# A change to a kernel

A Trainium2 kernel in raw Bass. Each change is traced through the code before it is run; then its result is given, and at the end why.

## The inputs

From the reference program:

~~~python
D_MODEL = 1024
BATCH = 1
SEQ = 512
DEPTH = 1
DEC_BATCH = 8
DEC_SEQ = 4
PAST_LEN = 4096
PAGE_SIZE = 128
H_RET = 4
DK_RET = D_MODEL // H_RET
DV_RET = 2 * DK_RET
D_RET_QK = H_RET * DK_RET
D_RET_V = H_RET * DV_RET
RET_CHUNK = 128
ROPE_BASE = 10000.0
GN_EPS = 1e-5
D_RNN = 1536
RNN_BLOCK = 128
N_RNN_BLOCKS = D_RNN // RNN_BLOCK
CONV_W = 4
LRU_C = 8.0
D_FF = -(-8 * D_MODEL // (3 * 256)) * 256
RMS_EPS = 1e-6
IN_WIDTHS = (D_RET_QK, D_RET_QK, D_RET_V, D_RET_V, D_RNN, D_RNN)
N_IN = sum(IN_WIDTHS)
SPLITS = tuple(int(s) for s in np.cumsum(IN_WIDTHS)[:-1])
kernel_name = "retnet_rglru_parallel_gated_decoder_step"
~~~

The reference program's inputs, by name, type and shape:

~~~text
x_prompt: float32 [1, 512, 1024]
x_sample: float32 [8, 4, 1024]
state_ret: float32 [1, 8, 4, 256, 512]
state_rnn_h: float32 [1, 8, 1536]
state_rnn_conv: float32 [1, 8, 3, 1536]
c_prompt: float32 [1, 1024]
c_sample: float32 [8, 1024]
w_ada: float32 [1, 1024, 6144]
b_ada: float32 [1, 6144]
norm_pre_mix: float32 [1, 1024]
norm_post_mix: float32 [1, 1024]
norm_pre_ffn: float32 [1, 1024]
norm_post_ffn: float32 [1, 1024]
w_in: float32 [1, 1024, 9216]
ret_gn_w: float32 [1, 2048]
w_br_ret: float32 [1, 2048, 1024]
conv_w: float32 [1, 4, 1536]
conv_b: float32 [1, 1536]
w_rg_a: float32 [1, 12, 128, 128]
b_rg_a: float32 [1, 1536]
w_rg_x: float32 [1, 12, 128, 128]
b_rg_x: float32 [1, 1536]
lru_param: float32 [1, 1536]
w_br_rnn: float32 [1, 1536, 1024]
w_mgate: float32 [1, 1024, 2048]
b_mgate: float32 [1, 2048]
w_out: float32 [1, 1024, 1024]
w_ffn_in: float32 [1, 1024, 5632]
w_ffn_out: float32 [1, 2816, 1024]
~~~

## The kernel

This version passes the check below. Parts that the changes do not touch are left out, as marked.

~~~python
from contextlib import ExitStack
import math
import numpy as np
import concourse.bass as bass
from concourse import mybir
ALU = mybir.AluOpType
ACT = mybir.ActivationFunctionType
F32 = mybir.dt.float32
F32R = mybir.dt.float32r
P = 128
D = 1024
KD = D // P
SEQ = 512
NB = 8
TS = 4
NS = NB * TS
T = SEQ + NS
HALF = T // 2
NSEQ = 1 + NB
PAST = 4096
H = 4
DK = 256
DV = 512
DR = 1536
NR = DR // P
# ... lines 26 to 28 left out
ET = DV // P
# ... lines 30 to 40 left out
CON = {}
# ... lines 42 to 49 left out
ADA_RING = 3
RING = 3
AHEAD = 2
COLS = 1024
ADA_CHUNK = 512
ADA_CHUNKS = 6 * D // ADA_CHUNK
ADA_PARTS = 4
ADA_START = 4
START_SLABS = ADA_START * ADA_PARTS
def gamma(h):
    return float(np.float32(1.0) - np.float32(2.0) ** np.float32(-5.0 - h))
class Plan:
    def __init__(self):
        self.slabs = []
        self.slab = {}
        self.tile = {}
        self.place = []
        self.kinds = {}
        self.steps = 0
        self.slab_end = {}
        self.tile_end = {}
        self.bank = {}
# ... lines 72 to 74 left out
    def add_slab(self, key, cols):
        self.slab[key] = len(self.slabs)
        kind = "ada" if key[0] == "ad" else "raw"
# ... lines 78 to 88 left out
    def whole(self, key, parts, kt):
        self.add_tile(key)
        for i in range(parts):
# ... lines 92 to 94 left out
        self.bank[key] = (b, self.uses[b])
        self.uses[b] += 1
    def use_pair(self, key, p):
        self.pair[key] = (p, self.pair_uses[p])
        self.pair_uses[p] += 1
# ... lines 100 to 102 left out
def retention_units(h):
    after = {("v", 0): [], ("v", 1): ["tv0"], ("v", 2): ["tv1"], ("v", 3): ["tv2"], ("k", 0): ["tv3", "tvs"],
             ("q", 0): ["tk"]}
    if h:
        after[("v", 0)].append("mean")
        after[("v", 2)].append("var")
        after.update({("br", 1): ["b0"], ("br", 3): ["sc", "b1"], ("br", 5): ["b2"], ("br", 7): ["o01", "b3"],
                      ("g", 0): ["b4", "o23", "b5"], ("g", 1): ["fs", "b6"], ("g", 2): ["b7"], ("g", 3): ["os"]})
    else:
        after.update({("g", 0): ["b0", "sc", "b1"], ("g", 1): ["o01", "b2", "o2", "b3"],
                      ("g", 2): ["o3", "b4", "fs", "b5"], ("g", 3): ["b6", "b7", "os"]})
    return after
# ... lines 115 to 121 left out
BN_PARTS = (NR // 2, NR // 2)
def later_slabs(name, m):
    first = START_SLABS + 2 * (m + (KD if name == "bn" else 0))
    return first, first + 1
def make_plan():
    pl = Plan()
    ring = [0]
    def bank(key):
        pl.use_bank(key, 4 + ring[0] % 3)
# ... lines 131 to 141 stand in the diff
        pl.add_tile(("br", h, m))
        pl.step(("br", h, m // 2, "w"), ("br", h, m))
    def mean(h):
        for half in range(2):
            bank(("mu", h, half))
    def var(h):
        for half in range(2):
# ... lines 149 to 175 left out
    for j in range(START_SLABS):
        chunk_slab(j)
    for n in range(NR):
        pl.whole(("xr", n), 1, [KD])
        if n:
            pl.use_pair(("r", n - 1), 2)
            pl.use_pair(("i", n - 1), 3)
        pl.whole(("gr", n), 1, [KD])
    pl.use_pair(("r", NR - 1), 2)
    pl.use_pair(("i", NR - 1), 3)
    for name, parts in (("gb", GB_PARTS), ("bn", BN_PARTS)):
# ... lines 187 to 192 left out
    for h in range(H):
        after = retention_units(h)
# ... lines 195 to 223 left out
def slab_source(w, key):
    kind = key[0]
    if kind == "ad":
        return w["w_ada"][key[1], key[3]]
    if kind in ("xr", "gr"):
# ... lines 229 to 233 left out
    if kind in "qkvg":
# ... lines 235 to 239 left out
    if kind == "wo":
        return w["w_out"][key[1]]
    if kind in ("fg", "fu"):
        return w["w_fin"][key[1], 0 if kind == "fg" else 1]
    off = sum(FO_PARTS[:key[3]]) * P
    return w["w_fo"][key[1], :, off:off + FO_PARTS[key[3]] * P]
def hybrid_layer_kernel(nc, w, out):
    pl = make_plan()
    def val(table, key):
        at, n = table[key]
        return slice(at, at + n)
    with ExitStack() as top:
        def sem(name):
            return top.enter_context(nc.semaphore(name))
        def sb(ctx, name, shape, dt=F32):
            return ctx.enter_context(nc.sbuf_tensor(name, shape, dt))
        ps = top.enter_context(nc.psum_tensor("ps", [P, 8, 512], F32))
# ... lines 257 to 263 left out
        mod = sb(top, "mod", [P, 48, NSEQ])
        scale1 = sb(top, "scale1", [P, KD, NSEQ])
        scale2 = sb(top, "scale2", [P, KD, NSEQ])
        gate1 = sb(top, "gate1", [P, KD, NSEQ])
        gate2 = sb(top, "gate2", [P, KD, NSEQ])
        eps_rms = sb(top, "eps_rms", [P, 1])
        eps_gn = sb(top, "eps_gn", [P, 1])
        c4 = sb(top, "c4", [P, NR])
        c2n = sb(top, "c2n", [P, NR])
        csil = sb(top, "csil", [P, KD, NSEQ])
        c_st = sb(top, "c_st", [P, KD, 2 * NSEQ], F32R)
        start = ExitStack()
        x_in = sb(start, "x_in", [P, KD, T])
        sq_in = sb(start, "sq_in", [P, 2, T])
        rs_in = sb(start, "rs_in", [P, T])
        tiny = sb(start, "tiny", [P, 6, 16])
        ada_raw = sb(start, "ada_raw", [P, START_SLABS, COLS])
        ada_row0 = sb(start, "ada_row0", [2 * NSEQ, 2, ADA_CHUNK])
        start.close()
# ... lines 283 to 289 stand in the diff
        y_hi = sb(rnn, "y_hi", [P, NR, T], F32R)
        y_lo = sb(rnn, "y_lo", [P, NR, T], F32R)
        xp = sb(rnn, "xp", [P, 2, 3 + SEQ])
        xs = sb(rnn, "xs", [P, 2, NB, 3 + TS])
        xc = sb(rnn, "xc", [P, 2, T])
        gr = sb(rnn, "gr", [P, 2, T])
        gelu_t = sb(rnn, "gelu_t", [P, T])
        gelu = sb(rnn, "gelu", [P, 2, T])
        rr = sb(rnn, "rr", [P, T])
        ii = sb(rnn, "ii", [P, 2, T])
        uu = sb(rnn, "uu", [P, 2, T])
        su = sb(rnn, "su", [P, 2, T])
        ee = sb(rnn, "ee", [P, 2, T])
        bb = sb(rnn, "bb", [P, T])
        hs = sb(rnn, "hs", [P, T])
        h0a = sb(rnn, "h0a", [P, NB])
        rnn.close()
# ... lines 307 to 348 left out
        vec_in, con_in, x_loaded, rg_in = sem("vec_in"), sem("con_in"), sem("x_loaded"), sem("rg_in")
        ada_in = [sem(f"ada_in{i}") for i in range(START_SLABS)]
        late_in = [sem(f"late_in{i}") for i in range(ADA_RING)]
        raw_in = [sem(f"raw_in{i}") for i in range(RAW)]
        cosin_in, dec_in, xres_in = sem("cosin_in"), sem("dec_in"), sem("xres_in")
        s_loaded = [sem(f"s_loaded{i}") for i in range(STATES)]
        stored = sem("stored")
        s_stored = [sem(f"s_stored{i}") for i in range(STATES)]
        s_hi_ready, s_lo_ready, crossed = sem("s_hi_ready"), sem("s_lo_ready"), sem("crossed")
        f_stored = [sem(f"f_stored{i}") for i in range(2)]
        hi_ready, lo_ready = sem("hi_ready"), sem("lo_ready")
        multiplied = sem("multiplied")
        taken = [sem(f"taken{i}") for i in range(2)]
        bank_full = {b: sem(f"bank_full{b}") for b in (4, 5, 6, 7)}
        bank_free = {b: sem(f"bank_free{b}") for b in (4, 5, 6, 7)}
# ... lines 364 to 369 stand in the diff
                                                                        "norm_summed"))
        rs_ready, x_scaled = sem("rs_ready"), sem("x_scaled")
        samples_ready = sem("samples_ready")
        x1_pool, y_pool = sem("x1_pool"), sem("y_pool")
        modulated, h_hi_ready, h_ready = sem("modulated"), sem("h_hi_ready"), sem("h_ready")
        sig_c, lru_e = sem("sig_c"), sem("lru_e")
        eps_ready, z_ready, c4_ready = sem("eps_ready"), sem("z_ready"), sem("c4_ready")
        hist_ready, tails_saved = sem("hist_ready"), sem("tails_saved")
        xc_ready, u_ready, e_ready, su_ready = sem("xc_ready"), sem("u_ready"), sem("e_ready"), sem("su_ready")
        gelu_arg, gelu_sig, gelu_ready, ix_ready = (sem(n) for n in ("gelu_arg", "gelu_sig", "gelu_ready", "ix_ready"))
        scanned, last_saved, y_ready = sem("scanned"), sem("last_saved"), sem("y_ready")
        q_ready, k_ready, qc_ready = sem("q_ready"), sem("k_ready"), sem("qc_ready")
        k3_ready, v3_ready = sem("k3_ready"), sem("v3_ready")
        vst_ready, kst_ready = sem("vst_ready"), sem("kst_ready")
        r_ready = sem("r_ready")
        mixed, mix_hi_ready, mix_ready, x1_ready = (sem(n) for n in ("mixed", "mix_hi_ready", "mix_ready", "x1_ready"))
        a_ready, y_done = sem("a_ready"), sem("y_done")
        def vcol(name, i, n=1):
            a = VEC[name][0] + i
            return vec[:, a:a + n]
# ... lines 390 to 395 left out
        def out_tile(key):
            p = pl.tile[key] % 2
            return ps[:, 2 * p:2 * p + 2, 0:HALF]
        def samples(ap):
            return ap[:, SEQ:T].rearrange("p (b t) -> p b t", t=TS)
        def wait_tile(eng, key):
            eng.wait_ge(multiplied, pl.tile_end[key])
        def took(key):
            return taken[pl.tile[key] % 2], pl.tile[key] // 2 + 1
        def wait_took(eng, key):
            eng.wait_ge(*took(key))
        def wait_full(eng, key):
            b, u = pl.bank[key]
            eng.wait_ge(bank_full[b], u + 1)
# ... lines 410 to 412 left out
        def wait_freed(eng, key):
            eng.wait_ge(*freed(key))
        def wait_pair(eng, key):
            p, u = pl.pair[key]
            eng.wait_ge(pair_full[p], u + 1)
        def pair_freed(key):
            p, u = pl.pair[key]
            return pair_free[p], u + 1
        def states_stored(eng):
            for i in range(STATES):
                eng.wait_ge(s_stored[i], 16 * len(range(i, H * NB, STATES)))
            for i in range(2):
                eng.wait_ge(f_stored[i], 16 * H)
        def gate_a(m):
            return work[:, (2, 3, 6, 7, 0, 1, 4, 5)[m], :]
        def square_of(k):
            return work[:, (4, 5, 0, 1)[k], :]
        def raw_slab(i):
            kind, n = pl.place[i]
# ... lines 432 to 442 stand in the diff
        def rnn_memory_free(eng):
# ... lines 444 to 450 stand in the diff
            def done(self, ins, signal=None, value=None, wait=True):
                signal = self.step if signal is None else signal
                ins.then_inc(signal, 1)
                if value is None:
                    value = self.count[id(signal)] = self.count.get(id(signal), 0) + 1
                if wait:
                    self.eng.wait_ge(signal, value)
        block = top.enter_context(nc.Block())
        @block.sync
        def _(sp):
            nxt = [0]
            def load_to(s):
                while nxt[0] <= s and nxt[0] < len(pl.slabs):
                    i = nxt[0]
                    key, cols = pl.slabs[i]
                    place, loaded, _, last = raw_slab(i)
                    if last is not None:
                        sp.wait_ge(lo_ready, last + 1)
                    sp.dma_start(place[:, 0:cols], slab_source(w, key)).then_inc(loaded, 16)
                    nxt[0] += 1
            sp.dma_start(vec[:], w["vec"]).then_inc(vec_in, 16)
            sp.dma_start(x_in[:], w["x"]).then_inc(x_loaded, 16)
            sp.dma_start(con[:], w["con"]).then_inc(con_in, 16)
# ... lines 474 to 480 stand in the diff
            load_to(pl.slab[("v", 0, 1, "w", 0)])
            rnn_memory_free(sp)
            sp.dma_start(cosin[:], w["cosin"]).then_inc(cosin_in, 16)
            for h in range(H):
                load_to(pl.slab[("k", h, 0, "w", 0)])
                if h:
                    wait_freed(sp, ("sc", h - 1, JT - 1))
                sp.dma_start(dec[:], w["dec"][h]).then_inc(dec_in, 16)
            load_to(pl.slab[("wo", KD - 1, "w", 0)])
            sp.wait_ge(mix_ready, KD)
            sp.dma_start(xr_[:], w["x"]).then_inc(xres_in, 16)
            load_to(len(pl.slabs) - 1)
            for k in NORM_ORDER:
                sp.wait_ge(y_done, k + 1 if k < DVE_TILES else 1)
                if k >= DVE_TILES:
                    sp.wait_ge(y_pool, k - DVE_TILES + 1)
                sp.dma_start(out["y"][:, k, :], xr_[:, k, :]).then_inc(stored, 16)
            sp.wait_ge(stored, 16 * (1 + KD))
        @block.tensor
        def _(pe):
# ... lines 501 to 504 left out
            def three_passes(dst, wslot, wcol, x_hi, x_lo, first, last):
                whi = w_hi[:, wslot, wcol:wcol + P]
                wlo = w_lo[:, wslot, wcol:wcol + P]
                for j, (a, b) in enumerate(((whi, x_hi), (whi, x_lo), (wlo, x_hi))):
                    for half in range(2):
                        mm = nc.tensor.matmul(dst[:, half, :], a, b[:, half * HALF:(half + 1) * HALF],
                                              start=first and j == 0, stop=last and j == 2)
                return mm
            def project(key, parts, hi, lo, ready=None, base=0, after=None, before_last=None):
                claim(key)
                k, total = 0, sum(parts)
                for i, n in enumerate(parts):
                    s = pl.slab[(*key, "w", i)]
                    pe.wait_ge(lo_ready, s + 1)
                    for j in range(n):
                        if ready is not None:
                            pe.wait_ge(ready, base + k + 1)
                        mm = three_passes(out_tile(key), s % RING, j * P, hi[:, k, :], lo[:, k, :],
                                          k == 0, k == total - 1)
                        k += 1
                    mm.then_inc(multiplied, 1)
                    if before_last is not None and i == len(parts) - 1:
                        before_last()
                    if after is not None:
                        after[i]()
            def take_bank(key):
                b, u = pl.bank[key]
                if u:
                    pe.wait_ge(bank_free[b], u)
                return ps[:, b, :], bank_full[b]
            def take_pair(key):
                p, u = pl.pair[key]
                if u:
                    pe.wait_ge(pair_free[p], u)
# ... lines 539 to 547 stand in the diff
                    for part in (w_hi, w_lo):
                        mm = nc.tensor.matmul(dst[0:2 * NSEQ, :], c_st[:, 2 * i + j, :],
                                              part[:, s % RING, j * ADA_CHUNK:(j + 1) * ADA_CHUNK],
                                              start=i == 0 and j == 0 and part is w_hi,
# ... lines 552 to 557 stand in the diff
                                             ccol("ident", 0, 2 * NSEQ, 2 * NSEQ))
                mm.then_inc(signal, 1)
            def add_squares(keys, src, k, n, squared, done=None):
                if k == 0:
                    for key in keys:
                        take_bank(key)
                pe.wait_ge(sq_ready, squared + k + 1)
                for half, key in enumerate(keys):
                    mm = nc.tensor.matmul(ps[:, pl.bank[key][0], 0:HALF], ccol("ones"),
                                          src[:, half * HALF:(half + 1) * HALF], start=k == 0, stop=k == n - 1)
                    if k == n - 1:
                        mm.then_inc(bank_full[pl.bank[key][0]], 1)
                if k < n - 1 and done is not None:
                    mm.then_inc(done, 1)
            pe.wait_ge(con_in, 16)
            for k in range(KD):
                pe.wait_ge(sq_ready, k + 1)
                for half in range(2):
                    mm = nc.tensor.matmul(ps[:, 6 + half, 0:HALF], ccol("ones"),
                                          sq_in[:, k % 2, half * HALF:(half + 1) * HALF],
                                          start=k == 0, stop=k == KD - 1)
                mm.then_inc(sq_used, 1)
            pe.wait_ge(cond_ready, 1)
            for c in range(ADA_START + 1):
                if c < ADA_START:
                    for q in range(c * ADA_PARTS, (c + 1) * ADA_PARTS):
                        modulation(q)
                if c:
                    pe.wait_ge(row_ready, c)
                    ada_turn(ada_row0[:, (c - 1) % 2, :], ps[:, 4, 8 * NSEQ * (c - 1):], turned0)
            def recurrent_gates(n):
# ... lines 589 to 591 left out
                for g, name in enumerate(("r", "i")):
                    dst, full = take_pair((name, n))
                    for half in range(2):
                        mm = nc.tensor.matmul(dst[:, half, 0:HALF], rg_w[:, n, g, :],
                                              xc[:, n % 2, half * HALF:(half + 1) * HALF], start=True, stop=True)
                    mm.then_inc(full, 1)
            for n in range(NR):
                project(("xr", n), [KD], h_hi, h_lo, h_ready if n == 0 else None, 0)
# ... lines 600 to 620 stand in the diff
                s = pl.slab[("br", h, m // 2, "w")]
                pe.wait_ge(lo_ready, s + 1)
                key = ("br", h, m)
                claim(key)
                for k in range(ET):
                    mm = three_passes(out_tile(key), s % RING, (k * 2 + m % 2) * P, r_hi[:, k, :],
                                      r_lo[:, k, :], k == 0, k == ET - 1)
                mm.then_inc(multiplied, 1)
            def total(keys, src, ready, value):
                pe.wait_ge(ready, value)
                for half, key in enumerate(keys):
                    dst, full = take_bank(key)
                    nc.tensor.matmul(dst[:, 0:HALF], ccol("ones"), src[:, half * HALF:(half + 1) * HALF],
                                     start=True, stop=True).then_inc(full, 1)
# ... lines 635 to 638 left out
            def turn_v(h, e):
                wait_took(pe, ("v", h, e))
                dst, full = take_bank(("tv", h, e))
                for j in range(JT):
                    mm = nc.tensor.transpose(dst[:, j * P:(j + 1) * P], vf[:, e % 2, j * P:(j + 1) * P], ccol("ident"))
                mm.then_inc(full, 1)
            def turn_samples(key, src, n):
                dst, full = take_bank(key)
                for d in range(n):
                    mm = nc.tensor.transpose(dst[0:3 * NS, d * P:(d + 1) * P], src[:, d, :], ccol("ident"))
                mm.then_inc(full, 1)
            def turn_k(h):
                pe.wait_ge(k_ready, h + 1)
                for half in range(2):
                    dst, full = take_bank(("tk", h, half))
                    for j in range(2):
                        for d in range(2):
                            mm = nc.tensor.transpose(dst[:, j * DK + d * P:j * DK + (d + 1) * P],
                                                     k_r[:, d, (2 * half + j) * P:(2 * half + j + 1) * P],
                                                     ccol("ident"))
                    mm.then_inc(full, 1)
                pe.wait_ge(k3_ready, h + 1)
                turn_samples(("tks", h), k3, 2)
            def score(h):
                pe.wait_ge(q_ready, h + 1)
                for j in range(JT):
                    dst, full = take_bank(("sc", h, j))
                    for d in range(2):
                        mm = nc.tensor.matmul(dst[:, 0:SEQ - j * P], k_r[:, d, j * P:(j + 1) * P],
                                              q_r[:, d, j * P:SEQ], start=d == 0, stop=d == 1)
                    mm.then_inc(full, 1)
                dst, full = take_bank(("scs", h))
                for d in range(2):
                    mm = nc.tensor.matmul(dst[0:NS, 0:NS], k_r[:, d, SEQ:T], q_r[:, d, SEQ:T],
                                          start=d == 0, stop=d == 1)
                mm.then_inc(full, 1)
            def outputs(h, tiles):
# ... lines 676 to 679 left out
                for o in tiles:
                    dst, full = take_bank(("o", h, o))
                    for j in range(JT):
                        mm = nc.tensor.matmul(dst[:, j * P:SEQ], v_tok[:, j, o * P:(o + 1) * P],
                                              scores(j), start=j == 0, stop=j == JT - 1,
                                              skip_group_check=True)
                    mm.then_inc(full, 1)
            def final_state(h):
                for half in range(2):
                    wait_freed(pe, ("tk", h, half))
                for d in range(2):
                    dst, full = take_bank(("fs", h, d))
                    for j in range(JT):
                        mm = nc.tensor.matmul(dst[:, :], k_tok[:, j, d * P:(d + 1) * P], v_tok[:, j, :],
                                              start=j == 0, stop=j == JT - 1)
                    mm.then_inc(full, 1)
            def sample(h, b):
# ... lines 697 to 703 left out
                at = 2 * NS * b
                for d in range(2):
                    e = slice(d * DV, (d + 1) * DV)
                    nc.tensor.matmul(ps[0:2 * NS, 7, :], q_st[:, d, at:at + 2 * NS], s_hi[:, e], start=b == 0 and d == 0,
                                     stop=False, skip_group_check=True)
                    mm = nc.tensor.matmul(ps[0:NS, 7, :], q_st[:, d, at:at + NS], s_lo[:, e], start=False, stop=False,
                                          skip_group_check=True)
                mm.then_inc(crossed, 1)
# ... lines 712 to 714 left out
                for d in range(2):
                    dst, full = take_bank(("sn", h, b, d))
                    mm = nc.tensor.matmul(dst[:, :], k_st[:, u % 2, d * P:(d + 1) * P], v_st[:, :],
                                          start=True, stop=True)
                    mm.then_inc(full, 1)
            def within_samples(h):
                wait_freed(pe, ("scs", h))
                wait_freed(pe, ("tvs", h))
                nc.tensor.matmul(ps[0:NS, 7, :], pms[:, :], v_raw[0:NS, :], start=False, stop=True,
                                 skip_group_check=True).then_inc(bank_full[7], 1)
            def turn_outputs(h):
                wait_freed(pe, ("os7", h))
                dst, full = take_bank(("os", h))
                for e in range(ET):
                    mm = nc.tensor.transpose(dst[:, e * 2 * NS:(e + 1) * 2 * NS], os_tok[:, e * P:(e + 1) * P],
                                             ccol("ident", 0, 2 * NS, 2 * NS))
                mm.then_inc(full, 1)
            def unit(h, name):
# ... lines 733 to 743 left out
                elif name[0] == "o" and name != "os":
                    outputs(h, [int(c) for c in name[1:]])
                elif name == "fs":
                    final_state(h)
                elif name[0] == "b":
                    sample(h, int(name[1]))
                elif name == "os":
                    turn_outputs(h)
                elif name == "mean":
                    mean_sums(h - 1)
            for h in range(H):
                after = retention_units(h)
                for name, i in head_tiles(h):
                    if name == "br":
                        branch(h - 1, i)
                    else:
                        project((name, h, i), [KD], h_hi, h_lo)
                    for u in after.get((name, i), ()):
                        unit(h, u)
            for m in range(KD):
                project(("ga", m), [KD], h_hi, h_lo)
# ... lines 765 to 771 left out
            for m in range(KD):
                project(("wo", m), [KD], h_hi, h_lo, mix_ready if m == 0 else None, 0)
# ... lines 774 to 776 left out
            for n in range(NF):
                project(("fg", n), [KD], h_hi, h_lo, h_ready if n == 0 else None, KD)
                project(("fu", n), [KD], h_hi, h_lo)
            pe.wait_ge(a_ready, NF)
            for m in range(KD):
                project(("fo", m), FO_PARTS, a_hi, a_lo)
            total(post2, rsn, norm_summed, 2)
        @block.scalar
        def _(act):
# ... lines 786 to 788 left out
            A = nc.scalar.activation
            def split_to(s):
                while nxt[0] <= s and nxt[0] < len(pl.slabs):
                    i = nxt[0]
                    cols = pl.slabs[i][1]
                    src, loaded, value, _ = raw_slab(i)
                    act.wait_ge(loaded, value)
                    if i >= RING:
                        act.wait_ge(multiplied, pl.slab_end[i - RING])
                    A(w_hi[:, i % RING, 0:cols], src[:, 0:cols], ACT.Copy).then_inc(hi_ready, 1)
                    nxt[0] += 1
            def ahead(key, part=0):
                split_to(pl.slab[(*key, "w", part)] + AHEAD)
            def evacuate(key, dst, func=ACT.Copy, **kw):
                wait_tile(act, key)
                do(A(halves(dst), out_tile(key), func, **kw), *took(key), wait=False)
            def square(x, dst, k, used, value):
                if k >= 2:
                    act.wait_ge(used, value)
                do(A(dst[:, k % 2, :], x, ACT.Square), sq_ready, wait=False)
            def hi_of_first():
                act.wait_ge(samples_ready, 1)
                for k in range(KD):
# ... lines 812 to 816 left out
                    do(A(h_hi[:, k, :], x_in[:, k, :], ACT.Copy), h_hi_ready, wait=False)
            def hi_of_second():
                for k in range(KD):
                    act.wait_ge(x_scaled, KD + k + 1)
                    t = a_tmp[:, k % 2, 0:SEQ]
                    do(A(t, t, ACT.Identity, scale=scale2[:, k, 0:1], bias=mod[:, 3 * KD + k, 0:1]))
                    do(A(h_hi[:, k, 0:SEQ], t, ACT.Copy), h_hi_ready, wait=False)
            def std(keys, dst, n, eps):
                for half in range(2):
                    wait_full(act, keys[half])
                    b = pl.bank[keys[half]][0]
                    do(A(dst[:, half * HALF:(half + 1) * HALF], ps[:, b, 0:HALF], ACT.Sqrt, bias=eps[:, 0:1],
                         scale=1.0 / n), *freed(keys[half]), wait=False)
            act.wait_ge(vec_in, 16)
            do(A(csil[:], vec[:, val(VEC, "c")].rearrange("p (k c) -> p k c", k=KD), ACT.Sigmoid), sig_c, wait=False)
            do(A(tiny[:, 0, 0:NR], vec[:, val(VEC, "lru")], ACT.Abs))
            do(A(tiny[:, 1, 0:NR], tiny[:, 0, 0:NR], ACT.Exp, scale=-1.0), lru_e, wait=False)
# ... lines 834 to 836 left out
            split_to(RING - 1)
            act.wait_ge(sq_used, KD)
            act.wait_ge(eps_ready, 1)
            do(A(halves(rs_in[:]), ps[:, 6:8, 0:HALF], ACT.Sqrt, bias=eps_rms[:, 0:1], scale=1.0 / D), std_ready,
               wait=False)
            for c in range(ADA_START):
                split_to(pl.slab[("ad", c, "w", ADA_PARTS - 1)] + AHEAD)
                act.wait_ge(multiplied, pl.tile_end[("ad", c)])
                if c >= 2:
                    act.wait_ge(turned0, c - 1)
                do(A(ada_row0[:, c % 2, :], ps[0:2 * NSEQ, c, :], ACT.Copy), row_ready, wait=False)
            hi_of_first()
            def gates(n):
# ... lines 850 to 853 left out
                    act.wait_ge(c4_ready, 1)
                i, u, e, root = (t[:, n % 2, :] for t in (ii, uu, ee, su))
                wait_pair(act, ("r", n))
                do(A(halves(rr[:]), ps[:, 4:6, 0:HALF], ACT.Sigmoid, bias=vcol("b_a", n)), *pair_freed(("r", n)))
                wait_pair(act, ("i", n))
                do(A(halves(i), ps[:, 6:8, 0:HALF], ACT.Sigmoid, bias=vcol("b_x", n)), *pair_freed(("i", n)),
                   wait=False)
# ... lines 861 to 874 stand in the diff
                if n >= 2:
                    act.wait_ge(xc_ready, n - 1)
                    act.wait_ge(tails_saved, n - 1)
                    act.wait_ge(ix_ready, n - 1)
                    wait_pair(act, ("i", n - 2))
                wait_tile(act, ("xr", n))
                t = out_tile(("xr", n))
                do(A(halves(xc[:, n % 2, :]), t, ACT.Identity, scale=vcol("conv_w", 4 * n + 3), bias=vcol("conv_b", n)),
                   wait=False)
                do(A(xp[:, n % 2, 3:3 + HALF], t[:, 0, :], ACT.Copy), wait=False)
                do(A(xp[:, n % 2, 3 + HALF:3 + SEQ], t[:, 1, 0:SEQ - HALF], ACT.Copy), wait=False)
                do(A(xs[:, n % 2, :, 3:3 + TS], t[:, 1, SEQ - HALF:HALF].rearrange("p (b t) -> p b t", t=TS),
                     ACT.Copy), *took(("xr", n)), wait=False)
                if n:
                    gates(n - 1)
                ahead(("gr", n))
                if n >= 2:
                    act.wait_ge(gelu_ready, n - 1)
                evacuate(("gr", n), gr[:, n % 2, :])
                act.wait_ge(gelu_arg, n + 1)
                do(A(gelu_t[:], gelu_t[:], ACT.Sigmoid, scale=GELU_C), gelu_sig, wait=False)
            for m in range(KD):
                ahead(("gb", m))
                if m == 0:
# ... lines 899 to 908 stand in the diff
                wait_full(act, ("scs", h))
                act.wait_ge(qc_ready, h + 1)
                for k in range(ET):
                    do(A(square_of(k), oo[:, k, :], ACT.Square), o_squared, wait=False)
            def turned(key, dst, src, **kw):
                wait_full(act, key)
                do(A(dst, src, ACT.Copy, **kw), *freed(key), wait=False)
            def spare(key):
                return ps[:, pl.bank[key][0], :]
# ... lines 918 to 928 left out
            def hi_of_state(u):
# ... lines 930 to 932 left out
                do(A(s_hi[:, :], state[:, u % STATES, :, :].rearrange("p d e -> p (d e)"), ACT.Copy), s_hi_ready,
                   wait=False)
            def unit(h, name):
# ... lines 936 to 941 left out
                elif name == "tk":
# ... lines 943 to 945 left out
                    for half in range(2):
                        wait_full(act, ("tk", h, half))
                        do(A(k_tok[:, 2 * half, :], spare(("tk", h, half))[:, 0:DK], ACT.Copy,
# ... lines 949 to 977 left out
            act.wait_ge(last_saved, NR)
            for h in range(H):
                after = retention_units(h)
# ... lines 981 to 1002 left out
            for m in range(KD):
                split_to(pl.slab[("br", H - 1, m // 2, "w")] + AHEAD)
                act.wait_ge(mixed, m + 1)
                do(A(h_hi[:, m, :], acc[:, m, :], ACT.Copy), mix_hi_ready, wait=False)
            def gated(name, m, gate, added):
# ... lines 1008 to 1011 left out
                do(A(halves(sqn[:, m % 2, :]), t, ACT.Square), sq_ready, wait=False)
                do(A(mo[:, m, 0:HALF], t[:, 0, :], ACT.Copy, scale=gate[:, m, 0:1]), wait=False)
                do(A(mo[:, m, HALF:SEQ], t[:, 1, 0:SEQ - HALF], ACT.Copy, scale=gate[:, m, 0:1]), wait=False)
                do(A(mo[:, m, SEQ:T], t[:, 1, SEQ - HALF:HALF], ACT.Copy), *took((name, m)), wait=False)
# ... lines 1016 to 1021 left out
            for i, k in enumerate(NORM_ORDER):
# ... lines 1023 to 1027 left out
                do(A(sqn[:, i % 2, :], xr_[:, k, :], ACT.Square), sq_ready, wait=False)
# ... lines 1029 to 1041 left out
        def _(dve):
# ... lines 1043 to 1046 left out
            def split_to(s):
                while nxt[0] <= s and nxt[0] < len(pl.slabs):
                    i = nxt[0]
                    cols = pl.slabs[i][1]
                    dve.wait_ge(hi_ready, i + 1)
                    V.tensor_tensor(w_lo[:, i % RING, 0:cols], raw_slab(i)[0][:, 0:cols],
                                    w_hi[:, i % RING, 0:cols].bitcast(F32), ALU.subtract).then_inc(lo_ready, 1)
                    nxt[0] += 1
# ... lines 1055 to 1083 left out
            def add_bias(c, n, src):
                t = ADA_CHUNK // P
                bias = vcol("b_ada", t * c, t * n).unsqueeze(2).to_broadcast([P, t * n, NSEQ])
                dst = mod[:, t * c:t * (c + n), :]
                parts = src[:, 0:2 * t * n * NSEQ].rearrange("p (t c) -> p t c", c=2 * NSEQ)
                do(V.tensor_tensor(dst, parts[:, :, 0:NSEQ], bias, ALU.add))
                return V.tensor_tensor(dst, dst, parts[:, :, NSEQ:2 * NSEQ], ALU.add)
            def channels(name):
                return vcol(name, 0, KD).unsqueeze(2).to_broadcast([P, KD, NSEQ])
            dve.wait_ge(turned0, ADA_START)
# ... lines 1094 to 1098 left out
            do(V.tensor_tensor(all_samples(x_in), all_samples(x_in), for_samples(shift1), ALU.add), samples_ready)
            for k in range(0, KD + 1):
                if k < KD and k % 2 == 0:
                    x = x_in[:, k, 0:SEQ]
                    do(V.tensor_scalar(x, x, scale1[:, k, 0:1], shift1[:, k, 0:1], ALU.mult, ALU.add), modulated,
# ... lines 1104 to 1106 left out
            def conv(n):
# ... lines 1108 to 1111 left out
                for j in range(3):
                    do(V.scalar_tensor_tensor(c, p[:, j:j + SEQ], vcol("conv_w", 4 * n + j), c, ALU.mult, ALU.add),
                       wait=False)
                    do(V.scalar_tensor_tensor(cs, s[:, :, j:j + TS], vcol("conv_w", 4 * n + j), cs, ALU.mult, ALU.add),
                       xc_ready if j == 2 else None)
            def decays(n):
# ... lines 1118 to 1120 left out
                do(V.tensor_scalar(e, e, 1.0, None, ALU.add))
                dve.wait_ge(su_ready, n + 1)
                do(V.scalar_tensor_tensor(u, u, 1.0, e, ALU.add, ALU.mult))
                do(V.scalar_tensor_tensor(e, u, -4.0, e, ALU.add, ALU.mult))
                do(V.tensor_scalar(u, e, -0.5, -1.0, ALU.mult, ALU.add))
            def recur(n):
# ... lines 1127 to 1131 left out
                do(V.tensor_tensor(h0a[:], first_a, vcol("h0", NB * n, NB), ALU.mult))
                do(V.tensor_tensor(first_b, first_b, h0a[:], ALU.add))
                do(V.memset(first_a, 0.0))
                if n:
                    dve.wait_ge(last_saved, n)
                do(V.tensor_tensor_scan(hs[:], u, bb[:], 0.0, ALU.mult, ALU.add), scanned)
                dve.wait_ge(gelu_ready, n + 1)
# ... lines 1139 to 1146 stand in the diff
                ahead(("gr", n))
                if n:
                    decays(n - 1)
                    if n == NR - 1:
                        split_to(pl.slab[("gb", 0, "w", 0)] + AHEAD)
                    recur(n - 1)
            for m in range(KD):
                ahead(("gb", m), 1)
                if m == 1:
                    decays(NR - 1)
                if m == 2:
# ... lines 1158 to 1176 stand in the diff
            do(V.tensor_tensor(gate2[:], mod[:, 5 * KD:6 * KD, :], channels("n_post2"), ALU.mult))
            def rope(name, h, i):
                dst, signal = (q_r, q_ready) if name == "q" else (k_r, k_ready)
                cos, sin = halves(cosin[:, 0, :]), halves(cosin[:, 1, :])
                x = out_tile((name, h, i))
                wait_tile(dve, (name, h, i))
                if i == 0:
                    do(V.tensor_tensor(halves(dst[:, 0, :]), x, cos, ALU.mult), wait=False)
                    do(V.tensor_tensor(halves(dst[:, 1, :]), x, sin, ALU.mult), *took((name, h, 0)), wait=False)
                else:
# ... lines 1187 to 1189 left out
                    do(V.tensor_tensor(dst[:, 1, :], dst[:, 1, :], rot[:, 1, :], ALU.add), signal)
            def spread_queries(h):
                cross = ccol("cross", h * NS, NS).unsqueeze(1).to_broadcast([P, 2, NS])
                do(V.tensor_tensor(q_x[:], q_r[:, :, SEQ:T], cross, ALU.mult))
                for d in range(2):
                    places = q_st[:, d, :].rearrange("p (b c) -> p b c", c=2 * NS + TS)
                    hi, lo = places[:, :, 0:TS], places[:, :, NS:NS + TS]
                    x = q_x[:, d, :].rearrange("p (b t) -> p b t", t=TS)
                    do(V.tensor_copy(hi, x))
                    do(V.tensor_tensor(lo, x, hi.bitcast(F32), ALU.subtract),
# ... lines 1200 to 1204 left out
            def centre(h):
                for half in range(2):
# ... lines 1207 to 1209 left out
                    mu = ps[:, pl.bank[key][0], 0:HALF].unsqueeze(1).to_broadcast([P, ET, HALF])
                    do(V.scalar_tensor_tensor(x, mu, -1.0 / DV, x, ALU.mult, ALU.add), *freed(key))
            def add_tiles(h):
                wait_full(dve, ("os", h))
                parts = ps[:, pl.bank[("os", h)][0], 0:ET * 2 * NS].rearrange("p (e c) -> p e c", e=ET)
                do(V.tensor_copy(oo[:, :, SEQ:T], parts[:, :, 0:NS]))
                do(V.tensor_tensor(oo[:, :, SEQ:T], oo[:, :, SEQ:T], parts[:, :, NS:2 * NS], ALU.add),
# ... lines 1217 to 1249 left out
            def mix_last(m):
# ... lines 1251 to 1255 left out
                do(V.tensor_tensor(acc[:, m, :], acc[:, m, :], ga, ALU.add), mixed, wait=False)
# ... lines 1257 to 1290 left out
            dve.wait_ge(last_saved, NR)
# ... lines 1292 to 1296 left out
            for h in range(H):
                after = retention_units(h)
# ... lines 1299 to 1399 left out
        def _(pool):
# ... lines 1401 to 1422 left out
            for n in range(NR):
# ... lines 1424 to 1441 left out
                wait_took(pool, ("gr", n))
# ... lines 1443 to 1468 left out
            for h in range(H):
                for e in range(ET):
# ... lines 1471 to 1473 left out
                    do(G.tensor_copy(v3[:, e, :].rearrange("p (r c) -> p r c", r=3),
                                     vf[:, e % 2, SEQ:T].unsqueeze(1).to_broadcast([P, 3, NS])), v3_ready, wait=False)
# ... lines 1476 to 1478 left out
                do(G.tensor_copy(k3[:].rearrange("p d (r c) -> p d r c", r=3),
                                 k_r[:, :, SEQ:T].unsqueeze(2).to_broadcast([P, 2, 3, NS])), k3_ready, wait=False)
                wait_freed(pool, ("tks", h))
                for b in range(NB):
# ... lines 1483 to 1493 left out
                    lo = slice(2 * NS, 3 * NS)
# ... lines 1495 to 1500 left out
            for i, (last, signal) in enumerate((("wo", x1_pool), ("fo", y_pool))):
# ... lines 1502 to 1506 left out
                for k in range(DVE_TILES, KD):
                    y, x = mo[:, k, 0:SEQ], xr_[:, k, 0:SEQ]
                    do(G.tensor_tensor(y, y, rsn[:, 0:SEQ], ALU.mult))
                    do(G.tensor_tensor(x, x, y, ALU.add), signal, wait=False)
def constants():
    con = np.zeros((P, NCON), np.float32)
    def put(name, rows, a):
        at, n = CON[name]
# ... lines 1515 to 1534 left out
def weight_tiles(w):
    kk, mm = w.shape
    return w.reshape(kk // P, P, mm // P, P).transpose(2, 1, 0, 3).reshape(mm // P, P, kk)
def kernel(**inputs):
# ... lines 1539 to 1541 left out
    at = {}
# ... lines 1543 to 1547 left out
    parts = {
# ... lines 1549 to 1563 left out
    q, k, v, g, xr, gr = (weight_tiles(win[:, a:b]) for a, b in zip(cuts[:-1], cuts[1:]))
# ... lines 1565 to 1580 left out
    arrays, ins, dst = {}, {}, {}
# ... lines 1582 to 1585 left out
    for name, shape in outs.items():
        dst[name] = nc.dram_tensor(f"out_{name}", shape, F32, kind="ExternalOutput").ap()
# ... lines 1588 to 1590 left out
    rnn = r["out_rnn"]
# ... lines 1592 to 1596 left out
~~~

## The check

Each version is built for the chip and then run in the instruction-level simulator with its race detector on. The run must end, and the outputs must be finite and agree with the reference within bounds. A version can fail by a data race, a semaphore race, a deadlock, NaN or inf, wrong values, a read of memory that it has not written, or a refusal by the build. The simulator fills memory that was never written with NaN and refuses most reads of bytes that still belong to an earlier tile. The race detector takes semaphore waits and drains, with what follows from them, as order. Queue order serves between TensorE's matmuls and transposes, except in the row-tile case below; on another engine it does not order a compute instruction's write after an earlier compute instruction's read, whatever the distance. It also counts as data races, when nothing orders them, two engines on one PSUM bank and 32-partition quadrant, reads included; two matmuls from different row tiles of one tiling mode into one bank and quadrant; and two Pool instructions in which different Q7 cores both read or both write the same 16 partitions, the cores being counted from each operand's start partition. A wait on an engine's compute instruction covers its earlier compute instructions. Most reads of SBUF or PSUM bytes last written under another tensor's name are refused, padding included.

## Change 1, to the kernel above

~~~diff
--- before.py
+++ after.py
@@ -131,11 +131,12 @@
         ring[0] += 1
     def chunk_slab(j):
         c, i = divmod(j, ADA_PARTS)
+        if c >= ADA_START:
+            if i == 0:
+                pl.use_pair(("ad", c), 2)
+            return
         pl.add_slab(("ad", c, "w", i), 2 * ADA_CHUNK)
         pl.step(("ad", c, "w", i), ("ad", c))
-        if i == 0 and c >= ADA_START:
-            pl.use_pair(("ad", c), 2)
-            pl.use_pair(("adt", c), 3)
     def br_tile(h, m):
         if m % 2 == 0:
             pl.add_slab(("br", h, m // 2, "w"), ET * 2 * P)
@@ -283,7 +284,6 @@
         gbr_scope = ExitStack()
         gbr = sb(gbr_scope, "gbr", [P, KD, T])
         rnn = ExitStack()
-        ada_row = sb(rnn, "ada_row", [2 * NSEQ, 2, ADA_CHUNK])
         ada_late = sb(rnn, "ada_late", [P, ADA_RING, COLS])
         rnn_out = sb(rnn, "rnn_out", [P, NR, 36])
         rg_w = sb(rnn, "rg_w", [P, NR, 2, P])
@@ -364,6 +364,7 @@
         pair_full = {b: sem(f"pair_full{b}") for b in (2, 3)}
         pair_free = {b: sem(f"pair_free{b}") for b in (2, 3)}
         dve_step, act_step, pool_step = sem("dve_step"), sem("act_step"), sem("pool_step")
+        late_used = sem("late_used")
         row_ready, turned0, cond_ready = sem("row_ready"), sem("turned0"), sem("cond_ready")
         sq_ready, sq_used, sq_added, std_ready = (sem(n) for n in ("sq_ready", "sq_used", "sq_added", "std_ready"))
         o_summed, o_squared, sq_summed, norm_summed = (sem(n) for n in ("o_summed", "o_squared", "sq_summed",
@@ -432,11 +433,7 @@
             if kind == "raw":
                 return (raw[:, n % RAW, :], raw_in[n % RAW], 16 * (n // RAW + 1),
                         pl.kinds[kind][n - RAW] if n >= RAW else None)
-            if n < START_SLABS:
-                return ada_raw[:, n, :], ada_in[n], 16, None
-            n -= START_SLABS
-            return (ada_late[:, n % ADA_RING, :], late_in[n % ADA_RING], 16 * (n // ADA_RING + 1),
-                    pl.kinds[kind][START_SLABS + n - ADA_RING] if n >= ADA_RING else None)
+            return ada_raw[:, n, :], ada_in[n], 16, None
         def scores(j):
             at = sum(SEQ - i * P for i in range(j))
             return pm[:, at:at + SEQ - j * P]
@@ -444,7 +441,7 @@
             for m in (KD - 2, KD - 1):
                 wait_took(eng, ("bn", m))
             eng.wait_ge(stored, 16)
-            wait_pair(eng, ("adt", ADA_CHUNKS - 1))
+            eng.wait_ge(late_used, ADA_PARTS * (ADA_CHUNKS - ADA_START))
         class Own:
             def __init__(self, eng, step):
                 self.eng, self.step, self.count = eng, step, {}
@@ -474,7 +471,16 @@
             load_to(START_SLABS + 1)
             sp.wait_ge(h_ready, KD)
             sp.dma_start(rg_w[:], w["w_rg"]).then_inc(rg_in, 16)
-            load_to(pl.slab[("bn", KD - 1, "w", 1)])
+            load_to(pl.slab[("gr", NR - 1, "w", 0)])
+            for name in ("gb", "bn"):
+                for m in range(KD):
+                    for i, q in enumerate(later_slabs(name, m)):
+                        load_to(pl.slab[(name, m, "w", i)])
+                        n = q - START_SLABS
+                        if n >= ADA_RING:
+                            sp.wait_ge(late_used, n - ADA_RING + 1)
+                        sp.dma_start(ada_late[:, n % ADA_RING, :], w["w_ada"][q // ADA_PARTS, q % ADA_PARTS])\
+                            .then_inc(late_in[n % ADA_RING], 16)
             sp.wait_ge(last_saved, NR)
             sp.wait_ge(tails_saved, NR)
             sp.dma_start(out["rnn"], rnn_out[:]).then_inc(stored, 16)
@@ -539,9 +545,10 @@
                 return ps[:, 2 * p:2 * p + 2, :], pair_full[p]
             def modulation(q):
                 c, i = divmod(q, ADA_PARTS)
-                if c >= ADA_START and i == 0:
-                    take_pair(("ad", c))
-                dst = ps[:, c if c < ADA_START else 4, :]
+                if c >= ADA_START:
+                    late_modulation(q)
+                    return
+                dst = ps[:, c, :]
                 s = pl.slab[("ad", c, "w", i)]
                 pe.wait_ge(lo_ready, s + 1)
                 for j in range(2):
@@ -552,6 +559,19 @@
                                               stop=i == ADA_PARTS - 1 and j == 1 and part is w_lo,
                                               skip_group_check=True)
                 mm.then_inc(multiplied, 1)
+            def late_modulation(q):
+                c, i = divmod(q, ADA_PARTS)
+                n = q - START_SLABS
+                if i == 0:
+                    take_pair(("ad", c))
+                pe.wait_ge(late_in[n % ADA_RING], 16 * (n // ADA_RING + 1))
+                for kk in range(2):
+                    for t in range(ADA_CHUNK // P):
+                        at = kk * ADA_CHUNK + t * P
+                        mm = nc.tensor.matmul(ps[:, 4, t * NSEQ:(t + 1) * NSEQ], ada_late[:, n % ADA_RING, at:at + P],
+                                              csil[:, 2 * i + kk, :], start=i == 0 and kk == 0 and t == 0,
+                                              stop=i == ADA_PARTS - 1 and kk == 1, skip_group_check=True)
+                mm.then_inc(late_used, 1)
             def ada_turn(rows, dst, signal):
                 for j in range(ADA_CHUNK // P):
                     mm = nc.tensor.transpose(dst[:, 2 * j * NSEQ:2 * (j + 1) * NSEQ], rows[:, j * P:(j + 1) * P],
@@ -600,21 +620,14 @@
                 if n:
                     recurrent_gates(n - 1)
                 project(("gr", n), [KD], h_hi, h_lo)
-            def turn_later(c):
-                pe.wait_ge(*pair_freed(("ad", c)))
-                dst, full = take_pair(("adt", c))
-                ada_turn(ada_row[:, c % 2, :], dst[:, 0, :], full)
             recurrent_gates(NR - 1)
             def project_with_modulation(name, m, parts, hi, lo):
-                c = ADA_START + (m + (KD if name == "bn" else 0)) // 2 - 1
-                project((name, m), parts, hi, lo, after=[lambda q=q: modulation(q) for q in later_slabs(name, m)],
-                        before_last=(lambda: turn_later(c)) if m % 2 == 0 and c >= ADA_START else None)
+                project((name, m), parts, hi, lo, after=[lambda q=q: modulation(q) for q in later_slabs(name, m)])
             for m in range(KD):
                 project_with_modulation("gb", m, GB_PARTS, h_hi, h_lo)
             pe.wait_ge(y_ready, NR)
             for m in range(KD):
                 project_with_modulation("bn", m, BN_PARTS, y_hi, y_lo)
-            turn_later(ADA_CHUNKS - 1)
             def branch(h, m):
                 if m == 0:
                     pe.wait_ge(r_ready, ET * (h + 1))
@@ -861,14 +874,6 @@
                 do(A(u, rr[:], ACT.Tanh, scale=c4[:, n:n + 1]), u_ready)
                 do(A(e, rr[:], ACT.Exp, scale=c2n[:, n:n + 1]), e_ready, wait=False)
                 do(A(root, u, ACT.Sqrt), su_ready, wait=False)
-            def modulation_rows(name, m):
-                c, i = divmod(later_slabs(name, m)[1], ADA_PARTS)
-                split_to(pl.slab[("ad", c, "w", i)] + AHEAD)
-                if i == ADA_PARTS - 1:
-                    act.wait_ge(multiplied, pl.tile_end[("ad", c)])
-                    if c >= ADA_START + 2:
-                        wait_pair(act, ("adt", c - 2))
-                    do(A(ada_row[:, c % 2, :], ps[0:2 * NSEQ, 4, :], ACT.Copy), *pair_freed(("ad", c)), wait=False)
             act.wait_ge(h_ready, KD)
             for n in range(NR):
                 ahead(("xr", n))
@@ -899,10 +904,8 @@
                     gates(NR - 1)
                 split_to(pl.slab[("gb", m, "w", 1)] + AHEAD)
                 evacuate(("gb", m), gbr[:, m, :], ACT.Sigmoid, bias=vcol("b_gb", m))
-                modulation_rows("gb", m)
             for m in range(KD):
                 split_to(pl.slab[("bn", m, "w", 1)] + AHEAD)
-                modulation_rows("bn", m)
             def gn_squares(h):
                 for half in range(2):
                     wait_freed(act, ("mu", h, half))
@@ -1139,8 +1142,12 @@
                 do(V.tensor_tensor(bb[:], hs[:], gelu[:, n % 2, :], ALU.mult))
                 split_x(y_hi[:, n, :], y_lo[:, n, :], bb[:], y_ready)
             def ada_out(c):
-                wait_pair(dve, ("adt", c))
-                do(add_bias(c, 1, ps[:, 6, :]), *pair_freed(("adt", c)))
+                dve.wait_ge(late_used, ADA_PARTS * (c - ADA_START + 1))
+                t = ADA_CHUNK // P
+                bias = vcol("b_ada", t * c, t).unsqueeze(2).to_broadcast([P, t, NSEQ])
+                do(V.tensor_tensor(mod[:, t * c:t * (c + 1), :],
+                                   ps[:, 4, 0:t * NSEQ].rearrange("p (t c) -> p t c", c=NSEQ), bias, ALU.add),
+                   *pair_freed(("ad", c)))
             for n in range(NR):
                 ahead(("xr", n))
                 conv(n)
@@ -1158,19 +1165,15 @@
                     recur(NR - 1)
                 if m and m % 2 == 0:
                     ada_out(ADA_START + m // 2 - 1)
-                c, i = divmod(later_slabs("gb", m)[1], ADA_PARTS)
-                split_to(pl.slab[("ad", c, "w", i)] + AHEAD)
             for m in range(KD):
                 ahead(("bn", m), 1)
+                if m % 2 == 0:
+                    ada_out(ADA_START + (KD + m) // 2 - 1)
                 wait_took(dve, ("gb", m))
                 wait_tile(dve, ("bn", m))
                 t, c = took(("bn", m))
                 do(V.tensor_tensor(halves(gbr[:, m, :]), halves(gbr[:, m, :]), out_tile(("bn", m)), ALU.mult), t, c,
                    wait=False)
-                if m % 2 == 0:
-                    ada_out(ADA_START + (KD + m) // 2 - 1)
-                c, i = divmod(later_slabs("bn", m)[1], ADA_PARTS)
-                split_to(pl.slab[("ad", c, "w", i)] + AHEAD)
             ada_out(ADA_CHUNKS - 1)
             do(V.tensor_tensor(gate1[:], mod[:, 2 * KD:3 * KD, :], channels("n_post"), ALU.mult))
             do(V.scalar_tensor_tensor(scale2[:], mod[:, 4 * KD:5 * KD, :], 1.0, channels("n_pre2"), ALU.add, ALU.mult))
~~~

### Trace

1. The diff, hunk by hunk.
- `chunk_slab`: late chunks (c >= 4) get no slab or step, only `use_pair(("ad", c), 2)` at i == 0. `adt` and pair 3 go.
- `ada_row` leaves the `rnn` scope (4096 bytes).
- `late_used` is a new semaphore.
- `raw_slab` loses its `ada_late` branch. `rnn_memory_free` waits `late_used` 32 in place of pair `adt` 11.
- SP loads `ada_late` itself, between the gb and bn slabs.
- `late_modulation` is new: fp32 weights from `ada_late` stationary, `csil` moving, output in bank 4, columns 0 to 35.
- `turn_later` and its calls go from TensorE; `modulation_rows` goes from ScalarE.
- `ada_out` reads bank 4 on VectorE. In the bn loop it moves ahead of the multiply. The splits of late slabs go.

2. Is the product right? `at = kk * ADA_CHUNK + t * P` selects K-tile 2i+kk and output tile t, since the old code used `c_st[:, 2 * i + j, :]` with columns `j * ADA_CHUNK`. The matmul gives lhsT.T @ rhs = [128 channels, 9]. Column t*9+s goes to `mod[:, 4c + t, s]` through `rearrange("p (t c) -> p t c", c=NSEQ)`. Operands are all F32 and in SBUF, and the output is 36 fp32 in one bank. VectorE has one PSUM input and an SBUF output. All legal. `csil` lives in `top`; the lines that complete it are left out, and TensorE has already waited `cond_ready`.

3. Do the start flags lose a sum? `start` is true only for i = kk = t = 0. The Trainium skill's PSUM page says that this clears the bits of the whole bank over the written quadrants. t = 1, 2, 3 of kk = 0 then overwrite, and every later one adds. This is its idiom for several groups in a bank with disjoint columns. Closed.

4. Counts. ADA_CHUNKS = 12, so there are 8 late chunks and 32 slabs. `later_slabs` gives q = 16+2m in gb and 32+2m in bn, so n runs 0 to 31. `ada_out(4)` at gb m = 2 waits 4, `ada_out(7)` at bn m = 0 waits 16, and `ada_out(11)` waits 32. Each late slab has one `then_inc(late_used, 1)`. These agree.

5. Is an `ada_late` slot overwritten early? n = 3 waits `late_used` 1, which is n = 0 consumed; n = 31 waits 29. TensorE waits 16*(n//3+1) on the slot's own semaphore, so n = 31 waits 176 on slot 1. Only one load per slot is in flight. The first loads follow SP's `h_ready` wait, as the old late loads did. Closed.

6. Deadlock among SP, VectorE and TensorE? Middle trip, bn m = 2: TensorE finishes part 0, signals `multiplied`, then `take_pair(("ad", 9))` needs `ada_out(8)`. VectorE reaches it after `ahead(("bn", 2), 1)`, which by ScalarE's version of `ahead` needs slab bn3 part 1. SP loads that after n = 22, which waits `late_used` 20; n = 0 to 19 are complete by then. ScalarE's hi copy of that slab needs slab minus 3 = bn2 part 0, already signalled. At bn m = 6, n = 30 waits 28, which bn5 has supplied. At gb m = 0, `take_pair` needs u = 12: the twelve r frees, the last in `gates(NR - 1)`, whose input TensorE issued earlier. No cycle.

7. The moved `ada_out(7)` waits `late_used` 16, which gb m = 7 gives before bn 0 starts. It waits on no later tile. Closed.

8. Bank 4 between late chunks: `take_pair` for chunk c waits `pair_free[2]` >= 12 + (c-4). VectorE's `*pair_freed(("ad", c))` increments it after the read. c = 5 waits 13, and `ada_out(4)` makes it 13. Closed for c = 5 to 11.

9. Who orders the read in `ada_out(11)` before the next write to bank 4? The removed `turn_later(ADA_CHUNKS - 1)` held `pe.wait_ge(*pair_freed(("ad", c)))`, which made TensorE wait for ScalarE's last read of bank 4. No wait on pair 2 replaces it after chunk 11. The next user comes from the ring: `pl.use_bank(key, 4 + ring[0] % 3)` starts at bank 4, and the first unit is `("v", 1): ["tv0"]`, so `("tv", 0, 0)` appears to be the ring's first key, bank 4 at use 0. `take_bank` has `if u:`, so use 0 waits for nothing.

10. Could TensorE be ordered indirectly? Its work before `turn_v(0, 0)` is v0, v1 and `wait_took(pe, ("v", h, e))`. Claims on two alternating output tiles rest on bn6 and bn7. Those are VectorE multiplies, and the bn7 one precedes `ada_out(ADA_CHUNKS - 1)` in the queue. The `lo_ready` waits need slabs v0 and v1, which are bn7 part 1 plus 1 and plus 2. `ahead(("bn", m), 1)` at m = 7 with AHEAD = 2 splits exactly these, before `ada_out(11)`. So they carry no order from the read.

11. Does taking v0 carry it? The head loops that take v tiles are left out. ScalarE has `evacuate` for such tiles, and VectorE's printed head work is rope and retention arithmetic. If ScalarE takes v0, its hi copies wait on loads and `multiplied`; none of these printed waits is on `ada_out(11)`. `rnn_memory_free` waits `late_used` 32, a TensorE event before the read. If VectorE took v0, the order would exist.

12. Would the old placement have hidden this? VectorE's old last read was bank 6, whose first ring use is tv2, after `("v", 3)`. Slabs v2 and v3 are split by VectorE after `ada_out(11)`, so `lo_ready` ordered it. Bank 4 now has a VectorE reader but is reused two tiles sooner, with the explicit wait removed.

13. Other memory: `ada_late` readers are now TensorE matmuls. `rnn_memory_free` waits 32 of them; ScalarE writes after a v tile follow TensorE, and VectorE itself waits 32. No fault appears there.

14. Weighing: arithmetic, counts and the slab pipeline hold. The one open edge is TensorE's transposes of `("tv", 0, 0)` into bank 4 against VectorE's read in `ada_out(11)`: same bank and all quadrants, with no printed semaphore between them. Timing likely favours the read, but the detector needs order. The forecast is a data race on bank 4, with some doubt from the left-out taking of v0.

Verdict before the run: it fails with a data race (chance of passing: 27 in 100).

### Result

The version failed with a data race.

~~~text
PsumBankConflict: PSUM bank conflict (core 0): PE WRITE(ps) and the earlier DVE READ(ps) both use PSUM bank 4, partitions 0-31, and nothing orders them: the earlier instruction is DVE instruction #344 and engine PE is only synchronized with DVE instructions through #343.
Prior Instruction I-14007 : DVE TensorTensor wait:S[late_used]>=32 out=[dt.float32@mod_set+396:[[432, 128], [1, 36]]] in=[dt.float32@ps_set+2048:[[4096, 128], [1, 36]], dt.float32@vec_set+44:[[664, 128], [1, 4], [0, 9]]] op=AluOpType.add  update:S[pair_free2]++1
Current Instruction I-3400 :  PE Matmult wait:S[taken0]>=21 out=[dt.float32@ps_set+2048:[[4096, 128], [1, 128]]] in=[dt.float32@con_set:[[560, 128], [1, 128]], dt.float32@work_set+3264:[[4352, 128], [1, 128]]] start_tensor_calc=True stop_tensor_calc=True is_transpose=True tile_size=(128, 128) tile_position=(0, 0) 
~~~

## Trying a fix

Step 9 found this. I-14007, DVE #344, is `ada_out(11)`: offset 396 is 44*9, `late_used` 32. I-3400 transposes `("tv", 0, 0)` after `taken0` 21, v0's taking, reaching only #343. TensorE needs pair 2's free count 20 where `turn_later` ended.

~~~diff
--- before.py
+++ after.py
@@ -629,4 +629,5 @@
             for m in range(KD):
                 project_with_modulation("bn", m, BN_PARTS, y_hi, y_lo)
+            pe.wait_ge(*pair_freed(("ad", ADA_CHUNKS - 1)))
             def branch(h, m):
                 if m == 0:
~~~

Pair 2 has 12 gate uses and 8 chunk uses, so the wait is for 20, raised only after the last read of bank 4. No deadlock appears: `ada_out(11)` needs `late_used` 32, issued earlier by TensorE, and slabs v0 and v1, whose splits rest on bn7 part 0 at most. Bank 6 and 7 gate reads are covered by the taking of gb0. A fault hidden by the shifted `rnn` memory remains possible, but is the smaller risk. Chance of passing: 85 in 100.

The patched version passed the check.

The run confirms that a wait for `("ad", 11)` before the head tiles orders bank 4 and brings no deadlock; the patched version was not run on a chip. It cures the fault and keeps the whole change. What it gives up is the chance of v0's and v1's matmuls overlapping `ada_out(11)`. The same wait ahead of the transposes of `turn_v(0, 0)` would keep that; no run tested it.

## Why change 1 failed

The check's text decides the case: two engines on one PSUM bank and 32-partition quadrant need an order, reads included. Before the change, `turn_later(ADA_CHUNKS - 1)` made TensorE wait for ScalarE's last read of bank 4.

On a chip an overlap would raise `PSUM_COLLISION`, says the Trainium skill's PSUM page. But v1's 48 matmuls lie between VectorE's bn7 multiply and the transpose, so whether it ever overlaps is unclear.

The trace in hindsight. The cause was reached as it happened. Steps 9 and 10 decided it, and both hold. The counts of steps 4, 5, 6 and 8 recount as given: 32 late slabs, 176 on slot 1, 29 for n = 31, 12 and 13 on `pair_free[2]`. So does step 12's tv2 as bank 6's first ring use.

Steps 9 and 11 rested on left-out lines, for the ring's first key and for who takes v0. The result settles both: tv0 is in bank 4, and taking v0 carries no order from the read. Steps 3 to 8 found the sums and slab pipeline sound, which the patched version supports.

To carry over. When a change deletes a consumer stage and moves the last PSUM read to another engine, find the next access to that bank and quadrant by another engine, under any key. Check that semaphores order it after the new read, directly or through other waits, above all where a first use skips its wait.
